# A change to a kernel

A Trainium2 kernel in Tile. Each change is traced through the code before it is run; then its result is given, and at the end why.

## The inputs

From the reference program:

~~~python
D_MODEL = 1024
BATCH = 1
SEQ = 256
DEPTH = 1
HEAD_DIM = 64
NSA_HEADS = 8
NSA_KV_GROUPS = 2
NSA_REP = NSA_HEADS // NSA_KV_GROUPS
CMP_BLOCK = 32
CMP_STRIDE = 16
CMP_HIDDEN = 128
SLC_BLOCK = 64
SLC_TOP = 16
NSA_WINDOW = 512
NSA_QBLOCK = 64
FORCE_SCORE = 1.0e4
DIL_CONFIGS = ((128, 1), (512, 4), (2048, 16))
DIL_GROUPS = 3
DIL_HEADS_PER_GROUP = 4
DIL_HEADS = DIL_GROUPS * DIL_HEADS_PER_GROUP
DIL_QBLOCK = 128
D_FF = 2816
CONV_WIDTH = 3
RMS_EPS = 1e-6
NEG_INF = -1e30
D_IN = (NSA_HEADS * HEAD_DIM + 6 * NSA_KV_GROUPS * HEAD_DIM + 3 * NSA_HEADS
        + 3 * DIL_HEADS * HEAD_DIM + 2 * D_MODEL)
kernel_name = "hybrid_nsa_dilated_gated_merge"
_drawn_inputs = setup_inputs
def setup_inputs(seed: int = 0) -> dict:
    key = jax.random.key(seed)
    ks = jax.random.split(key, 20)
    f = jnp.float32
    dh = HEAD_DIM
    def nrm(k, shape, scale):
        return jax.random.normal(k, shape, f) * scale
    return {
        "x": jax.random.normal(ks[0], (BATCH, SEQ, D_MODEL), f),
        "g_mix": 1.0 + nrm(ks[1], (DEPTH, D_MODEL), 0.01),
        "w_in": nrm(ks[2], (DEPTH, D_MODEL, D_IN), D_MODEL ** -0.5),
        "pe_cmp_k": nrm(ks[3], (DEPTH, CMP_BLOCK, dh), 0.1),
        "w_cmp_k1": nrm(ks[4], (DEPTH, CMP_BLOCK * dh, CMP_HIDDEN), (CMP_BLOCK * dh) ** -0.5),
        "w_cmp_k2": nrm(ks[5], (DEPTH, CMP_HIDDEN, dh), CMP_HIDDEN ** -0.5),
        "pe_cmp_v": nrm(ks[6], (DEPTH, CMP_BLOCK, dh), 0.1),
        "w_cmp_v1": nrm(ks[7], (DEPTH, CMP_BLOCK * dh, CMP_HIDDEN), (CMP_BLOCK * dh) ** -0.5),
        "w_cmp_v2": nrm(ks[8], (DEPTH, CMP_HIDDEN, dh), CMP_HIDDEN ** -0.5),
        "w_proj_nsa": nrm(ks[9], (DEPTH, NSA_HEADS * dh, D_MODEL), (NSA_HEADS * dh) ** -0.5),
        "w_proj_dil": nrm(ks[10], (DEPTH, DIL_HEADS_PER_GROUP * dh, D_MODEL), (DIL_HEADS_PER_GROUP * dh) ** -0.5),
        "w_out": nrm(ks[11], (DEPTH, D_MODEL, D_MODEL), D_MODEL ** -0.5),
        "g_ffn": 1.0 + nrm(ks[12], (DEPTH, D_MODEL), 0.01),
        "w_up": nrm(ks[13], (DEPTH, D_MODEL, 2 * D_FF), D_MODEL ** -0.5),
        "conv_w": nrm(ks[14], (DEPTH, CONV_WIDTH, D_FF), CONV_WIDTH ** -0.5),
        "conv_b": nrm(ks[15], (DEPTH, D_FF), 0.01),
        "w_down": nrm(ks[16], (DEPTH, D_FF, D_MODEL), D_FF ** -0.5),
        "g_final": 1.0 + nrm(ks[17], (D_MODEL,), 0.01),
    }
def setup_inputs(seed=0):
    import zlib
    import numpy as np
    out = dict(_drawn_inputs(seed))
    spreads = {}
    factors = {'g_mix': 8.0,
     'pe_cmp_k': 8.0,
     'pe_cmp_v': 9.743,
     'g_ffn': 30.866,
     'conv_b': 41.613,
     'g_final': 33.064}
    for name, (base, spread) in spreads.items():
        noise = np.random.default_rng([zlib.crc32(name.encode()), seed]).standard_normal(out[name].shape)
        drawn = base * np.exp(spread * noise) if base else spread * noise
        out[name] = __import__('jax').numpy.asarray(drawn.astype(out[name].dtype))
    for name, factor in factors.items():
        out[name] = (out[name] * factor).astype(out[name].dtype)
    return out
~~~

## The kernel

This version passes the check below. Parts that the changes do not touch are left out, as marked.

~~~python
from contextlib import ExitStack
import numpy as np
import concourse.bass as bass
import concourse.bacc as bacc
import concourse.masks as masks
import concourse.tile as tile
from concourse import mybir
from concourse.bass_utils import run_bass_kernel_spmd
F32 = mybir.dt.float32
F32R = mybir.dt.float32r
I32 = mybir.dt.int32
AF = mybir.ActivationFunctionType
OP = mybir.AluOpType
PSUM = bass.MemoryType.PSUM
S = 256
D = 1024
# ... lines 17 to 21 left out
BIG = 1e30
UW = 2240
SLOPE_A = [float(s) for s in (2.0 ** (-8.0 * np.arange(1, 9) / 8)).astype(np.float32)]
SLOPE_B = [float(s) for s in (2.0 ** (-8.0 * np.arange(1, 13) / 12)).astype(np.float32)]
INS = ["x", "g_mix", "w_in", "pe_cmp_k", "w_cmp_k1", "w_cmp_k2", "pe_cmp_v", "w_cmp_v1", "w_cmp_v2",
       "w_proj_nsa", "w_proj_dil", "w_out", "g_ffn", "w_up", "conv_w", "conv_b", "w_down", "g_final"]
def blocks(w):
    def kc(m, *rng):
        m = m.reshape(m.shape[0] // 128, 128, m.shape[1]).transpose(1, 0, 2)
# ... lines 31 to 41 stand in the diff
            b += [kc(wu, (c, c + 256)) for c in (j * 256, DFF + j * 256)]
        if j >= LAG:
            b.append(kc(wd[(j - LAG) * 256:(j - LAG + 1) * 256], (0, D)))
    return [m.reshape(128, -1) for m in b]
def small(w):
    def t(v):
        return v.reshape(-1, 128).T
    return np.concatenate([t(w["g_mix"]), t(w["g_ffn"]), t(w["conv_b"]), t(w["conv_w"]), t(w["pe_cmp_k"]),
                           t(w["pe_cmp_v"]), w["w_cmp_k2"][0], w["w_cmp_v2"][0]], axis=1)
class Unit:
    def __init__(self, n, mm, evac=None, split=None, pre=None):
        self.n, self.mm, self.evac, self.split, self.pre = n, mm, evac, split, pre
        self.raw = self.hi = self.lo = None
def build(ctx, tc, a, out):
    nc = tc.nc
    V, A, P, T = nc.vector, nc.scalar, nc.gpsimd, nc.tensor
    const = ctx.enter_context(tc.tile_pool(name="const", bufs=1))
    wraw = ctx.enter_context(tc.tile_pool(name="wraw", bufs=3))
    wsp = ctx.enter_context(tc.tile_pool(name="wsp", bufs=3))
    ps = ctx.enter_context(tc.tile_pool(name="ps", bufs=2, space=PSUM))
    ctx.enter_context(tc.manual_schedule())
    def pd(shape, tag="d"):
        return ps.tile([128] + shape, F32, name="ps_" + tag, tag=tag, bufs=1 if tag == "s" else 2)
    xT = const.tile([128, 8, S], F32, name="xT")
# ... lines 66 to 73 left out
    units = []
# ... lines 75 to 89 left out
    def parts(groups, w_stationary=True, start=True, stop=True):
        banks = set()
        for (bank, po, ks) in groups:
            for (wh, wl, xh, xl) in ks:
                for x in (xh, xl):
                    l, r = (wh, x) if w_stationary else (x, wh)
                    T.matmul(po, l, r, start=start and bank not in banks, stop=False, skip_group_check=True)
                    banks.add(bank)
        for (bank, po, ks) in groups:
            for n, (wh, wl, xh, xl) in enumerate(ks):
                l, r = (wl, xh) if w_stationary else (xh, wl)
                T.matmul(po, l, r, start=False, stop=stop and n == len(ks) - 1, skip_group_check=True)
    def w3(u, k):
        n = u.n // k
        return (u.hi[:, :u.n].rearrange("p (k c) -> p k c", k=k),
                u.lo[:, :u.n].rearrange("p (k c) -> p k c", k=k))
# ... lines 106 to 115 left out
    def mean_sq(acc, tag):
        p = pd([2], tag)
        for t in range(2):
            T.matmul(p[:, t:t + 1], acc[:, t * 128:(t + 1) * 128], inv_d, start=True, stop=True)
        return p
    def rstd_of(p, name):
        rs = const.tile([128, 2], F32, name=name)
        V.tensor_scalar(rs, p, EPS, None, op0=OP.add)
        P.tensor_tensor(out=rs, in0=rs, in1=nhalf, op=OP.pow)
        return rs
# ... lines 126 to 136 left out
    att = st.enter_context(tc.tile_pool(name="att", bufs=1))
    qa = att.tile([128, 4, S], F32, name="qa")
    Vn = att.tile([128, 2, 280], F32, name="Vn")
    qb = att.tile([128, 6, S], F32, name="qb")
    kb = att.tile([128, 6, S], F32, name="kb")
    vb = att.tile([128, 2, 3, 256], F32, name="vb")
    QS = att.tile([128, 8, S], F32R, name="QS")
    KH = att.tile([128, 2, 2, S], F32R, name="KH")
    KL = att.tile([128, 2, S], F32R, name="KL")
    XC = att.tile([128, 4, 520], F32R, name="XC", tag="MB")
    gates = att.tile([128, 2, 24], F32, name="gates")
    oah = att.tile([128, 4, S], F32R, name="oah")
    oal = att.tile([128, 4, S], F32R, name="oal")
    obh = att.tile([128, 2, S], F32R, name="obh")
    obl = att.tile([128, 2, S], F32R, name="obl")
    rt = {}
    def mmT(u, tiles, k, xh, xl, tag="d"):
        p = pd([len(tiles), S], tag)
        wh, wl = w3(u, k)
        parts([(0, p[:, i], [(wh[:, kt, c * 128:c * 128 + 128], wl[:, kt, c * 128:c * 128 + 128], xh[:, kt], xl[:, kt])
                             for kt in range(k)]) for i, c in enumerate(tiles)])
# ... lines 158 to 165 stand in the diff
            for n in chunks:
                for q, (l, r) in enumerate(((wh, hTh), (wl, hTh), (wh, hTl))):
                    for i in range(2):
                        for kt in range(k0, k0 + n):
                            T.matmul(u.p[:, i], l[:, kt, i * 128:i * 128 + 128], r[:, kt],
# ... lines 171 to 176 stand in the diff
        if 2 * n <= 512:
# ... lines 178 to 187 stand in the diff
    xr = {}
    def ev_cmp(u):
        R = rt["R"]
        t = att.tile([128, 2, 2, 128], F32, name="E", tag="E", bufs=2)
        f = att.tile([128, 4, 256], F32, name="PT", tag="PT", bufs=2)
        for i in range(2):
            p = u.p[:, i].rearrange("p (s two) -> p two s", two=2)
            Rv = R.rearrange("p (s two) -> p two s", two=2)
            for g in range(2):
                for par in range(2):
                    V.tensor_tensor(out=t[par * 64:par * 64 + 64, i, g, :], in0=p[g * 64:g * 64 + 64, par],
                                    in1=Rv[g * 64:g * 64 + 64, par], op=OP.mult)
            for hf in range(2):
                P.tensor_tensor(out=f[:, 2 * i + hf].rearrange("p (c m) -> p c m", m=8),
                                in0=t[:, i].rearrange("p g (c m) -> p (g c) m", m=8),
                                in1=peT[:, None, i * 16 + hf * 8:i * 16 + hf * 8 + 8].to_broadcast([128, 32, 8]),
                                op=OP.add)
        xr["f"] = f
    def split_cmp(i):
        f = xr["f"][:, 2 * i:2 * i + 2]
        hi, lo = XC[:, 2 * i:2 * i + 2, 0:256], XC[:, 2 * i:2 * i + 2, 256:512]
        A.activation(hi, f, AF.Copy)
        V.tensor_sub(lo, f, XC.bitcast(F32)[:, 2 * i:2 * i + 2, 0:256])
    units.append(Unit(2048, mm_chunks((2, 2, 2, 2)), ev_cmp))
    def ev_k(dst, lo, n=2, scale=None):
        def f(u):
            if scale is None:
                V.tensor_tensor(out=dst[:, lo:lo + n], in0=u.p, in1=bc(rt["R"], n), op=OP.mult)
# ... lines 216 to 221 stand in the diff
        for g in range(2):
            h = slice(g * 64, g * 64 + 64)
            o = slice(64 - g * 64, 128 - g * 64)
# ... lines 225 to 231 stand in the diff
            r = u.raw[:, i * 1024:i * 1024 + 1024].rearrange("p (m c) -> p m c", m=8)
            A.activation(d[:, :, 0], r, AF.Copy)
            V.tensor_sub(d[:, :, 1], r, dst.bitcast(F32)[:, :2048].rearrange("p (m h c) -> p m h c", m=8, h=2)[:, :, 0])
# ... lines 235 to 241 stand in the diff
                o = (m // 8) * 8 + m % 8
                x = XC[:, 2 * i + m // 8, o:o + 505:8]
                T.matmul(p[0:64, i].rearrange("p h c -> p (h c)"), x, w[:, m % 8], start=m == 0, stop=m == 15,
                         skip_group_check=True)
        return f
    def ev_v(u):
        for t in range(2):
            A.activation(Vn[:, t, :], u.p[t], AF.Copy, scale=rt["rs"][:, t:t + 1])
        A.activation(gates, Vn[:, :, 256:280], AF.Exp, scale=-1.0)
# ... lines 251 to 258 stand in the diff
            for g in range(2):
                h = slice(g * 64, g * 64 + 64)
                o = slice(64 - g * 64, 128 - g * 64)
                q = slice(g * 4 + 2 * i, g * 4 + 2 * i + 2)
# ... lines 263 to 270 stand in the diff
        units.append(Unit(2048, mm_plain, ev_k(kb, 2 * i)))
    def ev_vb(i):
        def f(u):
            for t in range(2):
                A.activation(vb[:, t, i, :], u.p[t], AF.Copy, scale=rt["rs"][:, t:t + 1])
        return f
    for i in range(3):
        units.append(Unit(2048, lambda u: mm_nat(u, 256), ev_vb(i)))
    ML = {}
    def ev_ml(i):
        def f(u):
            ab = i // 4
            if i % 4 == 0:
                ML[ab] = att.tile([128, 8, S], F32, name="ML%d" % ab, tag="MA" if ab == 0 else "MB")
            ev_k(ML[ab], 2 * (i % 4))(u)
# ... lines 286 to 324 stand in the diff
            V.tensor_tensor(out=x, in0=x, in1=u.p, op=OP.add)
            for k in range(2):
                split_x(2 * c + k, G2)
            if c == 0:
                rt["sqs"] = att.tile([128, 4, 2, S], F32, name="sqs", tag="MA")
            sq = rt["sqs"][:, c]
            P.tensor_tensor(out=sq, in0=x, in1=x, op=OP.mult)
            if c:
                P.tensor_tensor(out=sq, in0=sq, in1=rt["sq"], op=OP.add)
            rt["sq"] = sq
            if c == 3:
                rt["acc2"] = const.tile([128, S], F32, name="acc2")
                P.tensor_tensor(out=rt["acc2"], in0=sq[:, 0], in1=sq[:, 1], op=OP.add)
        return f
    for c in range(4):
        units.append(Unit(2048, mm_out, ev_out(c)))
    ffn = {}
    def ev_u(j):
        def f(u):
            f_ = ffn["pool"]
            U = f_.tile([128, 2, S + 2], F32, name="U", tag="U", bufs=2)
            V.memset(U[:, :, 0:2], 0.0)
            V.tensor_tensor(out=U[:, :, 2:], in0=u.p, in1=bc(rt["R2"], 2), op=OP.mult)
            C = f_.tile([128, 2, S], F32, name="C", tag="C", bufs=2)
            for c in range(2):
                t = 2 * j + c
                A.activation(C[:, c], U[:, c, 2:], AF.Identity, scale=CW(2, t), bias=CB[:, t:t + 1])
            for w in (1, 0):
                for c in range(2):
                    t = 2 * j + c
                    V.scalar_tensor_tensor(C[:, c], U[:, c, w:w + S], CW(w, t), C[:, c], op0=OP.mult, op1=OP.add)
            ffn["C", j] = C
        return f
    def pre_g(j):
        def f(u):
            C = ffn["C", j]
            A.activation(C, C, AF.Gelu_apprx_tanh)
            V.tensor_tensor(out=C, in0=C, in1=bc(rt["R2"], 2), op=OP.mult)
        return f
    def ev_g(j):
        def f(u):
            f_ = ffn["pool"]
            M = f_.tile([128, 2, S], F32, name="M", tag="M", bufs=2)
            V.tensor_tensor(out=M, in0=u.p, in1=ffn["C", j], op=OP.mult)
            ffn["M", j] = M
        return f
    def post_g(j):
        def f():
            f_ = ffn["pool"]
            M = ffn["M", j]
            h = f_.tile([128, 2, S], F32R, name="ah", tag="ah", bufs=4)
            l = f_.tile([128, 2, S], F32R, name="al", tag="al", bufs=4)
            A.activation(h, M, AF.Copy)
            V.tensor_sub(l, M, h.bitcast(F32))
            ffn["a", j] = (h, l)
        return f
    def mm_down_part(u, j, tcs):
        wh, wl = w3(u, 2)
# ... lines 383 to 388 left out
        def f(u):
            if j == 0:
                s2 = pd([2, 512], "s")
                ta = pd([512], "t")
                tb = pd([512], "t")
                ffn["y"] = [[s2[:, 0], s2[:, 1]], [ta, tb]]
            if j < NF - 2:
                mm_down_part(u, j, [(t, ch) for t in range(2) for ch in range(2)])
        return f
    def mm_up(j, o):
        def f(u):
            if j == 0 and o == 0:
                mm_chunks((6, 2))(u)
            else:
                u.p = mmT(u, [0, 1], 8, hTh, hTl, "do"[j % 2])
        return f
    NFIRST = len(units)
    downs = [Unit(2048, mm_down(j)) for j in range(NF)]
    for j in range(NF + LAG):
        if j < NF:
            units.append(Unit(2048, mm_up(j, 0), ev_u(j)))
            units.append(Unit(2048, mm_up(j, 1), ev_g(j), pre=pre_g(j)))
        if j >= LAG:
            units.append(downs[j - LAG])
    off = 0
    for u in units:
# ... lines 415 to 428 stand in the diff
        for j in range(4):
            for g in range(2):
                P.tensor_scalar(TC[:, :, j, g, :], cb, SLOPE_A[g * 4 + j], None, op0=OP.mult)
        for t in range(2):
            P.affine_select(out=TC[:, t].rearrange("p j g c -> p (j g) c"), in_=TC[:, t].rearrange("p j g c -> p (j g) c"),
                            pattern=[[0, 8], [-16, 16]], compare_op=OP.is_ge, fill=BIG, base=128 * t - 31,
                            channel_multiplier=1)
# ... lines 436 to 463 stand in the diff
        p = rt["ph"][0:64]
        A.activation(S2, p[:, :, 0], AF.Copy)
# ... lines 466 to 472 stand in the diff
    def cmp_gelu():
        hk = att.tile([128, 32], F32, name="hk")
        hv = att.tile([128, 4, 32], F32, name="hv")
        p = cmp_["ph"]
        A.activation(hk, p[:, 0], AF.Gelu_apprx_tanh)
# ... lines 478 to 484 stand in the diff
        cmp_["pkv"] = p
    def cmp_kv_ev():
        p = cmp_["pkv"]
        kc = cmp_["kc"]
        for g in range(2):
            V.tensor_copy(kc[g * 64:g * 64 + 64, g * 16:g * 16 + 16], p[g * 64:g * 64 + 64, g * 16:g * 16 + 16])
        vc = att.tile([128, 2, 64], F32, name="vc")
        for g in range(2):
            V.tensor_scalar(vc[:, g, :], p[:, 64:128], tabs["mg"][:, g:g + 1], None, op0=OP.mult)
        cmp_["vc"] = vc
    def make_mg():
        pi = att.tile([128, 1], I32, name="mgi")
        P.iota(pi, pattern=[[0, 1]], base=0, channel_multiplier=1)
        pj = att.tile([128, 1], I32, name="mgj")
        V.tensor_scalar(pj, pi, 16, None, op0=OP.bitwise_and)
        mg = att.tile([128, 2], F32, name="mg")
        V.tensor_scalar(mg[:, 0:1], pj, 0.0, None, op0=OP.is_equal)
        V.tensor_scalar(mg[:, 1:2], pj, 0.0, None, op0=OP.is_gt)
# ... lines 503 to 509 stand in the diff
            self.p = p
        def sm(self):
            E = att.tile([128, 2, 8, 16], F32, name="Ec", tag="c1")
            st_ = att.tile([128, 3, 2, 8], F32, name="cst")
            mn, dn, f = st_[:, 0], st_[:, 1], st_[:, 2]
            V.tensor_tensor(out=E, in0=self.p.rearrange("p t j (g c) -> p t (j g) c", g=2),
                            in1=tabs["TC"].rearrange("p t j g c -> p t (j g) c"), op=OP.add)
            V.tensor_reduce(out=mn, in_=E, op=OP.min, axis=mybir.AxisListType.X)
            V.tensor_tensor(out=E, in0=E, in1=mn[:, :, :, None].to_broadcast([128, 2, 8, 16]), op=OP.subtract)
            A.activation(E, E, AF.Exp, scale=-1.0)
            for t in range(2):
                V.tensor_tensor(out=E[:, t], in0=E[:, t], in1=tabs["M01"][:, t, None, :].to_broadcast([128, 8, 16]),
                                op=OP.mult)
            V.tensor_reduce(out=dn, in_=E, op=OP.add, axis=mybir.AxisListType.X)
            V.tensor_scalar(dn, dn, 1e-30, None, op0=OP.max)
            V.reciprocal(dn, dn)
            for t in range(2):
                V.tensor_tensor(out=f[:, t].rearrange("p (j g) -> p j g", g=2),
                                in0=dn[:, t].rearrange("p (j g) -> p j g", g=2),
                                in1=gates[:, t].rearrange("p (g j b) -> p j g b", g=2, j=4)[:, :, :, 0], op=OP.mult)
            V.tensor_tensor(out=E, in0=E, in1=f[:, :, :, None].to_broadcast([128, 2, 8, 16]), op=OP.mult)
            self.E = E
        def tr(self):
            p = pd([S], "t")
            for t in range(2):
                T.transpose(p[:, t * 128:(t + 1) * 128], self.E[:, t].rearrange("p h c -> p (h c)"), ident)
            self.pt = p
        def te(self):
            pT = att.tile([128, S], F32, name="pcT")
            V.tensor_copy(pT, self.pt)
            cmp_["pT"] = pT
        def pv(self):
            pass
        def fin(self):
            pass
    oA, oB = {}, {}
    class Nsa:
        def __init__(self, j, t):
            self.j, self.t, self.nk = j, t, 128 * (t + 1)
        def qk(self):
            j, t, nk = self.j, self.t, self.nk
            self.s = pd([2, 512], "s")
            for g in range(2):
                o = self.s[:, g, :2 * nk].rearrange("p (b k) -> p b k", b=2)
                q = QS[:, g * 4 + j, t * 128:(t + 1) * 128]
                h = slice(g * 64, g * 64 + 64)
                T.matmul(o, q, KH[:, g, :, :nk], start=True, stop=False)
                T.matmul(o, q[h], KL[h, :, :nk], start=False, stop=True)
        def sm(self):
            j, t, nk = self.j, self.t, self.nk
            E = att.tile([128, 1024], F32, name="E", tag="E", bufs=2)
# ... lines 561 to 566 stand in the diff
                    V.tensor_tensor_reduce(out=self.E[:, i], in0=self.s[:, g, b * nk:(b + 1) * nk],
                                           in1=tabs["TA"][:, g * 4 + j, 256 - nk:256], scale=1.0, scalar=3e38,
                                           op0=OP.add, op1=OP.min, accum_out=mn[:, i:i + 1])
            for i in range(4):
                A.activation(self.E[:, i], self.E[:, i], AF.Exp, bias=mn[:, i:i + 1], scale=-1.0,
                             accum_out=dn[:, i:i + 1])
            V.tensor_scalar(dn, dn, 1e-30, None, op0=OP.max)
            V.reciprocal(dn, dn)
            gt = gates[:, t].rearrange("p (g j b) -> p g j b", g=2, j=4)[:, :, j, 1:3]
            V.tensor_tensor(out=f.rearrange("p (g b) -> p g b", g=2), in0=dn.rearrange("p (g b) -> p g b", g=2),
                            in1=gt, op=OP.mult)
            for i in range(4):
                V.tensor_scalar(self.E[:, i], self.E[:, i], f[:, i:i + 1], None, op0=OP.mult)
        def tr(self):
            n = self.nk // 128
            self.pt = []
            sl = [(g, b, k) for k in range(n) for b in range(2) for g in range(2)]
            for q in range(n):
                p = pd([4, 128], "t")
                for i, (g, b, k) in enumerate(sl[4 * q:4 * q + 4]):
                    T.transpose(p[:, i], self.E[:, 2 * g + b, k * 128:(k + 1) * 128], ident)
                self.pt.append(p)
        def te(self):
            n = self.nk // 128
            self.PT = att.tile([128, 8, 128], F32, name="PT", tag="PT", bufs=2)
            for q in range(n):
                if q == 0:
                    A.activation(self.PT[:, 0:4], self.pt[0], AF.Copy)
                else:
                    V.tensor_copy(self.PT[:, 4:8], self.pt[1])
        def pv(self):
# ... lines 598 to 606 stand in the diff
                for b in range(2):
# ... lines 608 to 620 stand in the diff
        def qk(self):
            s, t, nk = self.s, self.t, self.nk
            pf = pd([2, 512], "s")
            self.ps = pf.rearrange("p b c -> p (b c)")[:, :3 * nk].rearrange("p (g k) -> p g k", g=3)
            h = slice((s % 2) * 64, (s % 2) * 64 + 64)
            for g in range(3):
                T.matmul(self.ps[:, g], qb[h, 2 * g + s // 2, t * 128:(t + 1) * 128],
                         kb[h, 2 * g + s // 2, :nk], start=True, stop=True)
        def sm(self):
            s, t, nk = self.s, self.t, self.nk
            E = att.tile([128, 1024], F32, name="E", tag="E", bufs=2)
# ... lines 632 to 638 stand in the diff
            V.reciprocal(dn, dn)
            V.tensor_scalar(self.E, self.E, dn, None, op0=OP.mult)
        def tr(self):
            n = self.nk // 128
            self.sl = [(g, k) for k in range(n) for g in range(3)]
            self.pt = []
            for i in range(0, len(self.sl), 4):
                p = pd([4, 128], "t")
                for q, (g, k) in enumerate(self.sl[i:i + 4]):
                    T.transpose(p[:, q], self.E[:, g, k * 128:(k + 1) * 128], ident)
                self.pt.append(p)
        def te(self):
            self.PT = att.tile([128, 8, 128], F32, name="PT", tag="PT", bufs=2)
            n = len(self.sl)
            A.activation(self.PT[:, 0:min(4, n)], self.pt[0][:, :min(4, n)], AF.Copy)
            if n > 4:
                V.tensor_copy(self.PT[:, 4:n], self.pt[1][:, :n - 4])
# ... lines 656 to 672 left out
    def load_to(n):
        nonlocal loaded
        while loaded < min(n, len(units)):
            load_unit(units[loaded])
# ... lines 677 to 681 left out
    for c in range(4):
        nc.sync.dma_start(xT[:, 2 * c:2 * c + 2], a["xT"][:, 2 * c:2 * c + 2])
        load_range(u0, c * 512, c * 512 + 512)
    for c in range(2):
        load_range(u1, c * 1024, c * 1024 + 1024)
    kc0 = att.tile([128, 32], F32, name="kc0")
    V.memset(kc0, 0.0)
    cmp_["kc"] = kc0
    for i in range(4):
        V.memset(XC.bitcast(F32)[:, i, 512:520], 0.0)
# ... lines 692 to 697 stand in the diff
        for kt in (2 * c, 2 * c + 1):
# ... lines 699 to 712 stand in the diff
    for i, u in enumerate(units):
        load_to(i + LA)
        for it in at(i - 3):
            it.fin()
        for it in at(i - 2):
# ... lines 718 to 735 stand in the diff
            gf = ffn["pool"].tile([128, D], F32, name="gf")
            nc.scalar.dma_start(gf, bass.AP(tensor=a["g_final"].tensor, offset=a["g_final"].offset,
                                            ap=[[0, 128], [1, D]]))
            X = ffn["pool"].tile([128, 2, D], F32, name="X")
            sq = ffn["pool"].tile([128, 512], F32, name="sq")
# ... lines 741 to 754 stand in the diff
        if i == NFIRST + 1:
            rt["R2"] = rows_of(rt["rs2"], "R2", "o")
            units[NFIRST].evac(units[NFIRST])
        if post:
            post.pop()()
        if u.pre:
            u.pre(u)
        if u.evac and i not in (0, NFIRST):
            u.evac(u)
        if i >= NFIRST and u.pre:
            post.append(post_g(len([q for q in units[:i] if q.pre])))
        for it in at(i - 2):
            it.pv()
        for it in at(i - 1):
# ... lines 769 to 778 stand in the diff
            p = pd([512], "o")
            for c in range(4):
                T.transpose(p[:, c * 128:c * 128 + 128], xT[:, 4 * h + c, t * 128:(t + 1) * 128], ident)
            A.activation(X[:, t, h * 512:(h + 1) * 512], p, AF.Copy)
    ss3 = const.tile([128, 4], F32, name="ss3")
    rs3 = const.tile([128, 2], F32, name="rs3")
    for t in range(2):
        for ch in range(2):
# ... lines 787 to 789 left out
            V.tensor_tensor(out=xs, in0=xs, in1=ffn["y"][t][ch], op=OP.add)
            A.activation(sq, xs, AF.Square, scale=1.0 / 32, accum_out=ss3[:, 2 * t + ch:2 * t + ch + 1])
            V.tensor_tensor(out=xs, in0=xs, in1=gf[:, ch * 512:(ch + 1) * 512], op=OP.mult)
            r = rs3[:, t:t + 1]
            if ch == 0:
                P.tensor_tensor(out=r, in0=ss3[:, 2 * t:2 * t + 1], in1=epsc, op=OP.add)
        P.tensor_tensor(out=r, in0=r, in1=ss3[:, 2 * t + 1:2 * t + 2], op=OP.add)
        P.tensor_tensor(out=r, in0=r, in1=nhalf[:, 0:1], op=OP.pow)
# ... lines 798 to 820 left out
~~~

## The check

Each version is built for the chip and then run in the instruction-level simulator with its race detector on. The run must end, and the outputs must be finite and agree with the reference within bounds. A version can fail by a data race, a semaphore race, a deadlock, NaN or inf, wrong values, a read of memory that it has not written, or a refusal by the build. The simulator fills memory that was never written with NaN and refuses most reads of bytes that still belong to an earlier tile. Tile gives a tile its slot at its first write; tiles of one tag take their slots in the order in which the code first writes them, while other ready work may be reordered; a deadlock over slots is found when the kernel is built.

## Change 1, to the kernel above

~~~diff
--- before.py
+++ after.py
@@ -31,11 +31,12 @@
         return np.concatenate([m[:, :, c0:c1] for c0, c1 in rng], axis=2)
     wi, wu, wd = w["w_in"][0], w["w_up"][0], w["w_down"][0]
     b = [kc(wi, (512, 768)), kc(wi, (768, 896), (1024, 1152)), kc(wi, (896, 1024), (1152, 1304)),
-         kc(w["w_cmp_k1"][0], (0, 128)), kc(w["w_cmp_v1"][0], (0, 128))]
-    b += [kc(wi, *[(h * 64, h * 64 + 64) for h in (2 * i, 2 * i + 4, 2 * i + 1, 2 * i + 5)]) for i in range(2)]
+         None, kc(w["w_cmp_k1"][0], (0, 128)), kc(w["w_cmp_v1"][0], (0, 128)), None]
+    for i in range(2):
+        b[3 + 3 * i] = kc(wi, *[(h * 64, h * 64 + 64) for h in (2 * i, 2 * i + 4, 2 * i + 1, 2 * i + 5)])
     b += [kc(wi, (c, c + 256)) for c in range(1304, DIN, 256)]
     pn = w["w_proj_nsa"][0].reshape(2, 4, 64, D).transpose(1, 0, 2, 3).reshape(512, D)
-    b += [kc(pn, (0, 512)), kc(pn, (512, 1024)), kc(w["w_proj_dil"][0], (0, D))]
+    b += [kc(w["w_proj_dil"][0], (0, D)), kc(pn, (0, 512)), kc(pn, (512, 1024))]
     b += [kc(w["w_out"][0], (c, c + 256)) for c in range(0, D, 256)]
     for j in range(NF + LAG):
         if j < NF:
@@ -158,8 +159,9 @@
         return p
     def mm_plain(u):
         u.p = mmT(u, [0, 1], 8, hTh, hTl)
-    def mm_chunks(chunks):
-        def f(u):
+    def mm_chunks(chunks, hooks=()):
+        def f(u):
+            hk = dict(hooks)
             u.p = pd([2, S])
             wh, wl = w3(u, 8)
             k0 = 0
@@ -171,6 +173,8 @@
                                      start=kt == 0 and i == 0 and q == 0, stop=kt == 7 and q == 2,
                                      skip_group_check=True)
                 k0 += n
+                if k0 in hk:
+                    hk[k0]()
         return f
     def mm_nat(u, n):
         wh, wl = w3(u, 8)
@@ -178,10 +182,8 @@
             p = pd([2, n])
             u.p = [p[:, 0], p[:, 1]]
         else:
-            u.p = []
-            for t in range(2):
-                pt = pd([n])
-                u.p.append(pt)
+            p = pd([2, 512], "s")
+            u.p = [p[:, 0, :n], p[:, 1, :n]]
         parts([(t if 2 * n > 512 else 0, u.p[t],
                 [(wh[:, kt], wl[:, kt], hTh[:, kt, t * 128:t * 128 + 128], hTl[:, kt, t * 128:t * 128 + 128])
                  for kt in range(8)]) for t in range(2)], False)
@@ -216,6 +218,9 @@
             else:
                 V.scalar_tensor_tensor(dst[:, lo:lo + n], u.p, scale, bc(rt["R"], n), op0=OP.mult, op1=OP.mult)
         return f
+    def norm1():
+        p = mean_sq(rt["acc1"], "o")
+        rt["rs"] = rstd_of(p, "rs")
     def ev_ka(u):
         k = att.tile([128, 2, S], F32, name="E", tag="E", bufs=2)
         V.tensor_tensor(out=k, in0=u.p, in1=bc(rt["R"], 2), op=OP.mult)
@@ -225,7 +230,7 @@
             A.activation(KH[h, g], k[h], AF.Copy)
             V.tensor_sub(KL[h], k[h], KH.bitcast(F32)[h, g])
             A.activation(KH[o, g], k[h], AF.Copy)
-    units.append(Unit(2048, mm_chunks((2, 2, 2, 2)), ev_ka))
+    units.append(Unit(2048, mm_chunks((2, 2, 2, 2), [(4, norm1)]), ev_ka))
     def split_w1(u, c0, c1):
         for i, dst in enumerate((u.hi, u.lo)):
             d = dst[:, :2048].rearrange("p (m h c) -> p m h c", m=8, h=2)
@@ -235,7 +240,7 @@
     def mm_w1(i):
         def f(u):
             if i == 0:
-                rt["ph"] = pd([2, 2, 128], "o")
+                rt["ph"] = pd([2, 2, 128])
             p = rt["ph"]
             for m in range(16):
                 w = (u.hi, u.lo)[m // 8][:, :2048].rearrange("p (m c) -> p m c", m=8)
@@ -251,8 +256,6 @@
         V.tensor_scalar(gates, gates, 1.0, None, op0=OP.add)
         V.reciprocal(gates, gates)
     units.append(Unit(2240, lambda u: mm_nat(u, 280), ev_v))
-    units.append(Unit(2048, mm_w1(0), split=split_w1))
-    units.append(Unit(2048, mm_w1(1), split=split_w1))
     def ev_qa(i):
         def f(u):
             ev_k(qa, 2 * i, scale=-0.125)(u)
@@ -263,8 +266,10 @@
                 A.activation(QS[h, q], qa[h, 2 * i:2 * i + 2], AF.Copy)
                 V.tensor_sub(QS[o, q], qa[h, 2 * i:2 * i + 2], QS.bitcast(F32)[h, q])
         return f
-    for i in range(2):
-        units.append(Unit(2048, mm_plain, ev_qa(i)))
+    units.append(Unit(2048, mm_plain, ev_qa(0)))
+    units.append(Unit(2048, mm_w1(0), split=split_w1))
+    units.append(Unit(2048, mm_w1(1), split=split_w1))
+    units.append(Unit(2048, mm_plain, ev_qa(1)))
     for i in range(3):
         units.append(Unit(2048, mm_plain, ev_k(qb, 2 * i, scale=-0.125)))
     for i in range(3):
@@ -286,39 +291,38 @@
         return f
     for i in range(8):
         units.append(Unit(2048, mm_plain, ev_ml(i)))
+    mixh, mixl = [], []
+    def mm_pd(u):
+        for h in range(4):
+            p = mmT(u, [2 * h, 2 * h + 1], 2, obh, obl, "do"[h % 2])
+            mB = ML[1][:, 2 * h:2 * h + 2]
+            V.tensor_tensor(out=mB, in0=p, in1=mB, op=OP.mult)
+    units.append(Unit(2048, mm_pd))
     def mm_pn(i):
         def f(u):
+            mh = att.tile([128, 4, S], F32R, name="mixh", tag="E", bufs=2)
+            ml = att.tile([128, 4, S], F32R, name="mixl", tag="PT", bufs=2)
+            mixh.append(mh)
+            mixl.append(ml)
             for h in range(2):
                 p = mmT(u, [2 * h, 2 * h + 1], 4, oah, oal)
-                m = ML[0][:, 4 * i + 2 * h:4 * i + 2 * h + 2]
+                hs = slice(4 * i + 2 * h, 4 * i + 2 * h + 2)
+                ho = slice(2 * h, 2 * h + 2)
+                m = ML[0][:, hs]
                 V.tensor_tensor(out=m, in0=p, in1=m, op=OP.mult)
+                V.tensor_tensor(out=m, in0=m, in1=ML[1][:, hs], op=OP.add)
+                A.activation(mh[:, ho], m, AF.Copy)
+                V.tensor_sub(ml[:, ho], m, mh.bitcast(F32)[:, ho])
         return f
     for i in range(2):
         units.append(Unit(2048, mm_pn(i)))
-    mixh, mixl = [], []
-    def mm_pd(u):
-        wh, wl = w3(u, 2)
-        for h in range(4):
-            if h % 2 == 0:
-                mh = att.tile([128, 4, S], F32R, name="mixh", tag="E", bufs=2)
-                ml = att.tile([128, 4, S], F32R, name="mixl", tag="PT", bufs=2)
-                mixh.append(mh)
-                mixl.append(ml)
-            p = mmT(u, [2 * h, 2 * h + 1], 2, obh, obl, "do"[h % 2])
-            hs = slice(2 * h, 2 * h + 2)
-            mB = ML[1][:, hs]
-            V.tensor_tensor(out=mB, in0=p, in1=mB, op=OP.mult)
-            P.tensor_tensor(out=mB, in0=mB, in1=ML[0][:, hs], op=OP.add)
-            ho = slice(2 * (h % 2), 2 * (h % 2) + 2)
-            A.activation(mh[:, ho], mB, AF.Copy)
-            V.tensor_sub(ml[:, ho], mB, mh.bitcast(F32)[:, ho])
-    units.append(Unit(2048, mm_pd))
     def mm_out(u):
         u.p = pd([2, S])
         wh, wl = w3(u, 8)
-        parts([(0, u.p[:, i], [(wh[:, kt, i * 128:i * 128 + 128], wl[:, kt, i * 128:i * 128 + 128],
-                                mixh[kt // 4][:, kt % 4], mixl[kt // 4][:, kt % 4]) for kt in range(8)])
-               for i in range(2)])
+        for k in range(4):
+            parts([(0, u.p[:, i], [(wh[:, kt, i * 128:i * 128 + 128], wl[:, kt, i * 128:i * 128 + 128],
+                                    mixh[kt // 4][:, kt % 4], mixl[kt // 4][:, kt % 4])
+                                   for kt in (2 * k, 2 * k + 1)]) for i in range(2)], start=k == 0, stop=k == 3)
     def ev_out(c):
         def f(u):
             x = xT[:, 2 * c:2 * c + 2]
@@ -415,14 +419,22 @@
         u.off = off
         off += 128 * u.n
     tabs = {}
+    base = att.tile([128, 256], F32, name="base")
+    pen = att.tile([128, 4, 256], F32, name="pen")
     def make_tables():
+        P.iota(base, pattern=[[-1, 256]], base=128, channel_multiplier=1, allow_small_or_imprecise_dtypes=True)
+        P.memset(pen, 0.0)
         E_ = att.tile([128, 1024], F32, name="E", tag="E", bufs=2)
-        scr = att.tile([128, 8, 128], F32, name="PT", tag="PT", bufs=2)
-        scr = scr.rearrange("p a b -> p (a b)")
-        base = scr[:, 0:256]
-        P.iota(base, pattern=[[-1, 256]], base=128, channel_multiplier=1, allow_small_or_imprecise_dtypes=True)
-        bi = scr.bitcast(I32)[:, 256:512]
+        bi = E_.bitcast(I32)[:, 0:256]
         P.iota(bi, pattern=[[-1, 256]], base=256, channel_multiplier=1)
+        pi = E_.bitcast(I32)[:, 256:768].rearrange("p (a b) -> p a b", a=2)
+        for i, r in enumerate((4, 16)):
+            V.tensor_scalar(pi[:, i], bi, r - 1, None, op0=OP.bitwise_and)
+            V.tensor_scalar(pen[:, 2 + i], pi[:, i], 0.0, BIG, op0=OP.is_gt, op1=OP.mult)
+        P.affine_select(out=pen, in_=pen, pattern=[[0, 4], [-1, 256]], compare_op=OP.is_ge, fill=BIG,
+                        base=128, channel_multiplier=1)
+        P.affine_select(out=pen[:, 1], in_=pen[:, 1], pattern=[[1, 256]], compare_op=OP.is_ge, fill=BIG,
+                        base=0, channel_multiplier=-1)
         cb = att.tile([128, 2, 16], F32, name="cb")
         P.iota(cb, pattern=[[128, 2], [-16, 16]], base=-31, channel_multiplier=1, allow_small_or_imprecise_dtypes=True)
         TC = att.tile([128, 2, 4, 2, 16], F32, name="TC")
@@ -436,28 +448,9 @@
         M01 = att.tile([128, 2, 16], F32, name="M01")
         V.tensor_scalar(M01, cb, 0.0, None, op0=OP.is_ge)
         TA = att.tile([128, 8, 256], F32, name="TA", tag="MA")
-        for h in (0, 4, 1, 5, 2, 6, 3, 7):
-            P.tensor_scalar(TA[:, h], base, SLOPE_A[h], None, op0=OP.mult)
-            P.affine_select(out=TA[:, h], in_=TA[:, h], pattern=[[-1, 256]], compare_op=OP.is_ge, fill=BIG,
-                            base=128, channel_multiplier=1)
-        pen = scr[:, 512:1024].rearrange("p (a b) -> p a b", a=2)
-        pi = E_.bitcast(I32)[:, 0:512].rearrange("p (a b) -> p a b", a=2)
-        for i, r in enumerate((4, 16)):
-            V.tensor_scalar(pi[:, i], bi, r - 1, None, op0=OP.bitwise_and)
-            V.tensor_scalar(pen[:, i], pi[:, i], 0.0, BIG, op0=OP.is_gt, op1=OP.mult)
-        TB = att.tile([128, 4, 3, 256], F32, name="TB")
-        for s in range(4):
-            for g in range(3):
-                t = TB[:, s, g]
-                P.tensor_scalar(t, base, SLOPE_B[g * 4 + s], None, op0=OP.mult)
-                P.affine_select(out=t, in_=t, pattern=[[-1, 256]], compare_op=OP.is_ge, fill=BIG,
-                                base=128, channel_multiplier=1)
-                if g == 0:
-                    P.affine_select(out=t, in_=t, pattern=[[1, 256]], compare_op=OP.is_ge, fill=BIG,
-                                    base=0, channel_multiplier=-1)
-                else:
-                    P.tensor_tensor(out=t, in0=t, in1=pen[:, g - 1], op=OP.add)
-        tabs.update(TC=TC, M01=M01, TA=TA, TB=TB)
+        tabs.update(TC=TC, M01=M01, TA=TA)
+    def table(out, slope, kind):
+        V.scalar_tensor_tensor(out, base, slope, pen[:, kind], op0=OP.mult, op1=OP.add)
     cmp_ = {}
     def cmp_sum():
         S2 = att.tile([64, 2, 128], F32, name="S2", tag="c1")
@@ -466,7 +459,8 @@
         V.tensor_tensor(out=S2, in0=p[:, :, 1], in1=S2, op=OP.add)
         cmp_["S2"] = S2
     def cmp_fold():
-        p = pd([2, 32], "o")
+        cmp_["cm"] = pd([512], "o")
+        p = cmp_["cm"][:, 0:64].rearrange("p (i c) -> p i c", i=2)
         for i in range(2):
             T.matmul(p[:, i], cmp_["S2"][:, i], tabs["E2"], start=True, stop=True)
         cmp_["ph"] = p
@@ -478,7 +472,7 @@
         A.activation(hv, p[:, 1, None, :].to_broadcast([128, 4, 32]), AF.Gelu_apprx_tanh)
         cmp_["hk"], cmp_["hv"] = hk, hv
     def cmp_kv():
-        p = pd([160], "o")
+        p = cmp_["cm"][:, 64:224]
         for g in range(2):
             T.matmul(p[g * 64:g * 64 + 64, 0:32], w2[:, 0, :], cmp_["hk"], start=True, stop=True)
         T.matmul(p[:, 64:128], cmp_["hv"].rearrange("p r c -> p (r c)"), w2[:, 1, :], start=True, stop=True)
@@ -503,7 +497,7 @@
         tabs["mg"] = mg
     class Cmp:
         def qk(self):
-            p = pd([2, 4, 32], "t")
+            p = cmp_["cm"][:, 256:512].rearrange("p (t j c) -> p t j c", t=2, j=4)
             for t in range(2):
                 for j in range(4):
                     T.matmul(p[:, t, j], qa[:, j, t * 128:(t + 1) * 128], cmp_["kc"], start=True, stop=True)
@@ -561,6 +555,9 @@
             self.E = E[:, :4 * nk].rearrange("p (a k) -> p a k", a=4)
             st_ = att.tile([128, 12], F32, name="ast", tag="ast", bufs=2)
             mn, dn, f = st_[:, 0:4], st_[:, 4:8], st_[:, 8:12]
+            if t == 1:
+                for g in range(2):
+                    table(tabs["TA"][:, g * 4 + j], SLOPE_A[g * 4 + j], 0)
             for g in range(2):
                 for b in range(2):
                     i = 2 * g + b
@@ -598,9 +595,6 @@
             j, t = self.j, self.t
             if t == 1:
                 oA[j] = pd([S], "o")
-                T.matmul(oA[j], cmp_["vc"][j * 32:j * 32 + 32].rearrange("p g d -> p (g d)"),
-                         cmp_["pT"][j * 32:j * 32 + 32, :], start=True, stop=False, skip_group_check=True,
-                         tile_position=(j * 32, 0))
             n = self.nk // 128
             i = 0
             for k in range(n):
@@ -608,13 +602,20 @@
                     for g in range(2):
                         T.matmul(oA[j][g * 64:g * 64 + 64, t * 128:(t + 1) * 128],
                                  Vn[:, k, b * 128 + g * 64:b * 128 + g * 64 + 64], self.PT[:, i],
-                                 start=False, stop=t == 0 and k == n - 1 and b == 1, skip_group_check=True)
+                                 start=t == 1 and i < 2, stop=False, skip_group_check=True)
                         i += 1
+            if t == 0 and j:
+                cmp_pv(j)
         def fin(self):
-            j = self.j
-            if self.t == 0:
-                A.activation(oah[:, j], oA[j], AF.Copy)
-                V.tensor_sub(oal[:, j], oA[j], oah.bitcast(F32)[:, j])
+            if self.t == 0 and self.j:
+                nsa_out(self.j)
+    def cmp_pv(j):
+        T.matmul(oA[j], cmp_["vc"][j * 32:j * 32 + 32].rearrange("p g d -> p (g d)"),
+                 cmp_["pT"][j * 32:j * 32 + 32, :], start=False, stop=True, skip_group_check=True,
+                 tile_position=(j * 32, 0))
+    def nsa_out(j):
+        A.activation(oah[:, j], oA[j], AF.Copy)
+        V.tensor_sub(oal[:, j], oA[j], oah.bitcast(F32)[:, j])
     class Dil:
         def __init__(self, s, t):
             self.s, self.t, self.nk = s, t, 128 * (t + 1)
@@ -632,7 +633,11 @@
             self.E = E[:, :3 * nk].rearrange("p (g k) -> p g k", g=3)
             st_ = att.tile([128, 12], F32, name="ast", tag="ast", bufs=2)
             mn, dn = st_[:, 0:1], st_[:, 4:5]
-            V.tensor_tensor_reduce(out=self.E, in0=self.ps, in1=tabs["TB"][:, s, :, 256 - nk:256], scale=1.0,
+            if t == 1:
+                tabs["TB"] = att.tile([128, 3, 256], F32, name="TB", tag="TB", bufs=2)
+                for g in range(3):
+                    table(tabs["TB"][:, g], SLOPE_B[g * 4 + s], g + 1)
+            V.tensor_tensor_reduce(out=self.E, in0=self.ps, in1=tabs["TB"][:, :, 256 - nk:256], scale=1.0,
                                    scalar=3e38, op0=OP.add, op1=OP.min, accum_out=mn)
             A.activation(self.E, self.E, AF.Exp, bias=mn, scale=-1.0, accum_out=dn)
             V.tensor_scalar(dn, dn, 1e-30, None, op0=OP.max)
@@ -692,6 +697,12 @@
     E2 = att.tile([64, 32], F32, name="E2")
     V.tensor_tensor(out=E2, in0=ident[0:64, 0:32], in1=ident[0:64, 32:64], op=OP.add)
     tabs["E2"] = E2
+    A.activation(kc0, kc0, AF.Copy)
+    wm = att.tile([128, 512], F32, name="PT", tag="PT", bufs=2)
+    V.memset(wm, 0.0)
+    pw = pd([512], "t")
+    for n in (512, 512, 256):
+        T.matmul(pw[:, :n], wm[:, :128], wm[:, :n], start=True, stop=True)
     load_to(3)
     sq1 = att.tile([128, 8, S], F32, name="sq1", tag="MA")
     for c in range(4):
@@ -699,14 +710,17 @@
             split_x(kt, G1)
         split_range(u0, c * 512, c * 512 + 512)
     for c in range(4):
-        A.activation(sq1[:, 2 * c:2 * c + 2], xT[:, 2 * c:2 * c + 2], AF.Square)
+        q = sq1[:, 2 * c:2 * c + 2]
+        P.tensor_tensor(out=q, in0=xT[:, 2 * c:2 * c + 2], in1=xT[:, 2 * c:2 * c + 2], op=OP.mult)
+        if c:
+            P.tensor_tensor(out=q, in0=q, in1=sq1[:, 2 * c - 2:2 * c], op=OP.add)
         split_range(u1, c * 512, c * 512 + 512)
-    for n in (4, 2, 1):
-        P.tensor_tensor(out=sq1[:, 0:n], in0=sq1[:, 0:n], in1=sq1[:, n:2 * n], op=OP.add)
-    items = {7: [Cmp()]}
+    rt["acc1"] = sq1[:, 0]
+    P.tensor_tensor(out=rt["acc1"], in0=sq1[:, 6], in1=sq1[:, 7], op=OP.add)
+    items = {8: [Cmp()]}
     seq = [Nsa(j, t) for j in range(4) for t in (1, 0)] + [Dil(s, t) for s in range(4) for t in (1, 0)]
     for n, it in enumerate(seq):
-        items.setdefault(7 + n, []).append(it)
+        items.setdefault(5 + n, []).append(it)
     def at(i):
         return items.get(i, [])
     post = []
@@ -718,18 +732,17 @@
             it.te()
         for it in at(i - 1):
             it.sm()
-        if i == 2:
-            split_cmp(0)
-            split_cmp(1)
-        if i == 5:
+        if i == 6:
             cmp_sum()
-        if i == 6:
+        if i == 7:
             cmp_gelu()
-        if i == 7:
+        if i == 8:
             cmp_kv_ev()
-        if i == 24:
-            for m in range(2):
-                A.activation(ML[m], ML[m], AF.Sigmoid)
+        if i == 11:
+            nsa_out(0)
+        if i in (23, 24):
+            m = ML[i - 23]
+            A.activation(m, m, AF.Sigmoid)
         if i == NFIRST:
             st.close()
             ffn["pool"] = ctx.enter_context(tc.tile_pool(name="ffn", bufs=1))
@@ -741,14 +754,13 @@
         u.mm(u)
         if 2 <= i + 2 < len(units):
             split_unit(units[i + 2])
-        if i == 0:
-            p = mean_sq(sq1[:, 0], "o")
-            rt["rs"] = rstd_of(p, "rs")
-            make_mg()
-            make_tables()
         if i == 1:
             rt["R"] = rows_of(rt["rs"], "R", "o")
             u0.evac(u0)
+            split_cmp(0)
+            split_cmp(1)
+            make_mg()
+            make_tables()
         if i == NFIRST:
             p = mean_sq(rt["acc2"], "o")
             rt["rs2"] = rstd_of(p, "rs2")
@@ -769,10 +781,12 @@
             it.tr()
         for it in at(i):
             it.qk()
-        if i == 5:
+        if i == 6:
             cmp_fold()
-        if i == 6:
+        if i == 7:
             cmp_kv()
+        if i == 10:
+            cmp_pv(0)
         if NFIRST + 4 <= i < NFIRST + 8:
             q = i - NFIRST - 4
             t, h = q // 2, q % 2
~~~

### Trace

1. Hunks in diff order.
- `blocks`: blocks 3 and 6 become the q weights, 4 and 5 the `w_cmp_*1`; `w_proj_dil` moves before `pn`.
- `mm_chunks` gains `hooks`; `norm1` runs at `k0 == 4` of unit 1.
- `mm_nat` (n=280): one `[2, 512]` tile on tag "s".
- `rt["ph"]` moves from tag "o" to "d".
- Units 3..6 become qa0, w1(0), w1(1), qa1.
- `mm_pd` precedes `mm_pn`, which allocates `mixh`/`mixl`; `mm_out` runs in four K parts.
- `base`, `pen` become own tiles; `table` fills `TA`, `TB` late on VectorE.
- `cmp_["cm"]`, one "o" bank, holds fold, kv and Cmp scores.
- `cmp_pv`, `nsa_out` split off; PV start flags change.
- Warm-up `wm` ("PT"), `pw` ("t"); `sq1` built on GpSimd.
- Schedule: Cmp at 8, Nsa from 5, table building at i=1.

2. Do blocks match units? Indices: 0 cmp, 1 ka, 2 v, 3 qa0, 4, 5 w1, 6 qa1, 7-9 qb, 10-12 kb, 13-15 vb, 16-23 ml, 24 pd, 25-26 pn, 27-30 out. `b[3 + 3 * i]` fills 3 and 6; dil precedes `pn`. They agree.

3. Norm. `sq1` chunk c accumulates chunk c-1, so `sq1[:, 6] + sq1[:, 7]` holds all eight; GpSimd on SBUF only, same partitions. `norm1` at i=1 writes `rt["rs"]` before `rows_of(rt["rs"], ...)`. Its `start=True` matmuls hit an "o" bank, not unit 1's open "d" bank.

4. Item times. `seq[n]` at a=5+n: qk at a, sm and tr at a+1, te and pv at a+2, fin at a+3. Nsa(j,1): a=5+2j; Nsa(j,0): 6+2j; Dil: 13..20; Cmp: 8.
- Nsa(0,1).qk, i=5, reads `QS[:, 0]`, `QS[:, 4]`: `ev_qa(0)` (i=3) writes 0,1,4,5. Nsa(2,1), i=9, needs 2,6 from `ev_qa(1)` at 6.
- Cmp.qk, i=8: `qa` complete at 6, `kc` from `cmp_kv_ev` earlier in i=8.
- Dil(0,1).qk at the end of i=13: `kb` complete at 12. Its pv at 15 follows `u.evac(u)` of unit 15, so `vb` is whole.
- Last Dil fin at 23, before `mm_pd` at 24. `oah[:, 3]` at 15.
- Sigmoid on `ML[0]` at 23 (written by 19), `ML[1]` at top of 24 (written by 23), once each.

5. Tag "d", two slots. i=0 unit 0, i=1 unit 1; unit 0 is evacuated at i=1. Unit 2 now sits on "s", released by `ev_v` at i=2. i=3 qa0; i=4 `rt["ph"]`, held to `cmp_sum` at top of i=6; i=5 allocates nothing; i=6 takes qa0's slot. `[2,2,128]` fp32 is 2048 B, one bank. `mm_w1(1)` restarts the bank at i=5, clearing bits only of the finished K half. Closed by `start=m == 0`.

6. Tag "o", two slots, in write order: norm1's tile, `rows_of` (i=1, both read at once), `cm` (end of i=6), `oA[0]` (pv, i=7), `oA[1]` (pv, i=9), `oA[2]` (pv, i=11), `oA[3]` (13). Can a third tile be needed while two live?
- `oA[1]` at i=9 needs `cm` free: its last reader is Cmp.sm's add at top of i=9, earlier in the code.
- `oA[2]` at i=11 needs `oA[0]` or `oA[1]` free: `nsa_out(1)` (by fin) and `nsa_out(0)` at top of i=11.
- `oA[3]` at 13: `oA[1]` was read by fin at 8+3=11. `oA[2]` fin at 13 precedes Dil's first pv at 15; Dil's pv and fin lines are left out.
No cycle arises.

7. `cm` columns: fold 0:64, kv 64:224, scores 256:512, disjoint. Every matmul there is `start=True, stop=True`. The Trainium skill, "PSUM — Partial Sum Buffer", states that a first matmul clears bits, not data, over its bank and written quadrants, so earlier regions survive. `cmp_kv`'s third matmul overwrites `p[:, 64:128]` only; the read `p[g*64:.., g*16:g*16+16]` lies inside 0:32, which was written.

8. `oA[j]` flags. t=1: i=0 (g=0) and i=1 (g=1) start, on partitions 0:64 and 64:128, so all four quadrants are cleared and neither clears the other. i=2..7 accumulate in columns 128:256. t=0 writes columns 0:128 with `start=False`: bits clear, first write overwrites, b=1 adds. `cmp_pv(j)` then adds over all 128×256, bits all set. No other tile shares the live bank. `cmp_pv(0)` at end of i=10 follows Cmp.te at 10; `cmp_pv(1)` at pv of Nsa(1,0), i=10, also follows te, which sits above `u.mm(u)`. `vc` is written at 8. The sums are whole.

9. Tables. `pen` is zeroed, kinds 2, 3 get the dilation penalty, the causal select covers all four (`[0,4]`), kind 1 gets the window. `table` gives `base*slope + pen`: masked entries about 1e30, finite. `g + 1` maps groups to kinds 1, 2, 3 as before; kind 0 serves `TA`. `bi` 0:256 and `pi` 256:768 do not overlap. t=1 precedes t=0, so `TA[:, g*4+j]` and `TB` are written first; Dil(s,0).sm reads `tabs["TB"]` before Dil(s+1,1).sm rebinds it. `scalar_tensor_tensor` has SBUF inputs at partition 0 and an immediate.

10. Tag "MA", one slot. `sq1` is last read by `mean_sq` at i=1. `TA` is first written at i=6, last read at i=13; `ML[0]` first written at 16. "MB": `XC` read to i=5, `ML[1]` at 20. `sqs` at i=27 follows `mm_pn(1)` at 26.

11. Tags "E" and "PT", two slots each. "PT": `wm` is read by three warm-up matmuls, then `f` (i=1) read by `split_cmp` at once. "E" at i=1: `t`, `E_`, then `k` in `ev_ka`, which needs `t` released; its GpSimd readers in `ev_cmp` come earlier in the code. Attention: one E a trip, plus `mixh` at 25, 26 after the last tr at 21. Tag "c1": `S2` read at end of 6, `Ec` at 9. Tag "t" at i=9: tr of Cmp takes one, Nsa(1,0) (n=1) one; both read by te at 10. Nsa(1,1)'s two tiles from i=8 were read at top of 9. The count is exactly two.

12. Warm-up: fp32 matmul, `pw[:, :512]` one bank, inputs zeroed by `V.memset(wm, 0.0)`. `pw` has no reader; its release depends on its writers only. `A.activation(kc0, kc0, AF.Copy)` follows the memset.

13. Merge. `mB = p*ML[1]`, then `m = p*ML[0] + ML[1][:, hs]`, hi/lo split. `mm_out`: `start=k == 0` with fresh `banks` starts once; both halves then overwrite clear columns and accumulate. `mm_nat`: banks 0 and 1 of "s" each start, 280 ≤ 512.

14. Space. `TB` falls from 12 KiB to 2×3 KiB; `base` and `pen` add 5 KiB: net lower. PSUM tags stay at 2+2+2+2 banks.

15. No fault appears in the printed lines. The tightest points are the slot hand-overs on "o" and "t" at i=9 and i=11, each released earlier in the code. The riskiest new access is the t=0 PV write with `start=False` into `oA[j]`; `start=t == 1 and i < 2` closes it by clearing all four quadrants beforehand. Dil's pv/fin and the split helpers are left out. The forecast is a pass.

Verdict before the run: it passes the check (chance of passing: 66 in 100).

### Result

The version passed the check.

## Why change 1 passed

A near version read memory that it had not written, or went out of bounds:

~~~text
RuntimeError: Attempt to read data for sbuf tensor ML1_1927 (id: 172) accessed memory that's potentially conflicting with
  - XC_93 (line 147, 
~~~

From that version to this one:

~~~diff
--- before.py
+++ after.py
@@ -741,7 +741,7 @@
         if i == 11:
             nsa_out(0)
-        if i == 23:
-            for m in range(2):
-                A.activation(ML[m], ML[m], AF.Sigmoid)
+        if i in (23, 24):
+            m = ML[i - 23]
+            A.activation(m, m, AF.Sigmoid)
         if i == NFIRST:
             st.close()
~~~

The near version's fault lies on tag "MB". `XC` and `ML[1]` share it with `bufs=1`, and `ML[1]` is filled in four pieces. The eight `ev_ml(i)` units are 16 to 23; `ab = i // 4` gives `ML[1]` to units 20 to 23, each writing two planes through `ev_k(ML[ab], 2 * (i % 4))`. Unit 23 writes planes 6:8, in `u.evac(u)`, below `u.mm(u)` in the loop body. The sigmoid stands above `u.mm(u)`.

In the near version, `if i == 23: for m in range(2)` read all of `ML[1]` before that evacuation. The read covered planes 6:8, not yet written under that name. The message names the pair: a read of `ML1_1927` conflicting with `XC_93`, the earlier holder of the slot. The rule is the checker's: it refuses most reads of bytes that still belong to an earlier tile, and this activation's read is one of them. The order comes from the code.

`if i in (23, 24): m = ML[i - 23]` keeps it right. `ML[0]`, complete at 19, is gated at 23. `ML[1]` is gated at the top of 24, after unit 23's evacuation and before `mm_pd` reads it. The kernel before the change was protected by `if i == 24`. On a chip (not run), the near version's later evacuation would likely overwrite planes 6:8 with values that never pass the sigmoid.

The trace in hindsight. Step 4 decided it: "`ML[1]` at top of 24 (written by 23)" is the order that the near version broke.

Step 6's counts recompute correctly, and its "No cycle arises" stands.

Steps 3, 4 and 6 rested on left-out lines: `rows_of`, and Dil's pv and fin. Step 12 assumed how Tile releases `pw`, which has no reader. The pass settles these, and the hand-overs on "o" and "t", for the build and the simulator only. Step 15 ranked the `start=False` PV write riskiest; the near run points at the sigmoid on `ML[1]`.

To carry over. When an in-place operation on a whole tile is moved to an earlier trip of a hand-scheduled loop, find the trip and the place in the body where the last piece of that tile is written, and check that the operation stands after it. On a shared tag with `bufs=1` the unwritten piece still holds the earlier tile's bytes, where that tile wrote them.
